# A change to a kernel

A Trainium2 kernel in Tile for eight cores. Each change is traced through the code before it is run; then its result is given, and at the end why.

## The inputs

From the reference program:

~~~python
D_MODEL = 1024
BATCH = 1
SEQ = 2048
DEPTH = 1
D_MIX = 2 * D_MODEL
D_POOL = D_MIX // 2
D_MLSTM = D_MIX - D_POOL
POOL_WINDOWS = (2, 4, 8, 16)
N_POOL_GROUPS = len(POOL_WINDOWS)
POOL_GROUP_DIM = D_POOL // N_POOL_GROUPS
N_HEADS = 4
HEAD_DIM = D_MLSTM // N_HEADS
QKV_BLOCK = 4
N_QKV_BLOCKS = D_MLSTM // QKV_BLOCK
CONV_WIDTH = 5
CHUNK = 128
N_DIRS = 2
EPS = 1e-6
NEG_INF = -1e30
kernel_name = "hymba_pool_mlstm_bidir_block"
_drawn_inputs = setup_float32
def setup_float32(seed: int = 0) -> dict:
    key = jax.random.key(0)
    ks = jax.random.split(key, 20)
    nrm = jax.random.normal
    f32 = jnp.float32
    x = nrm(ks[0], (BATCH, SEQ, D_MODEL), f32)
    norm_in_g = 1.0 + 0.1 * nrm(ks[1], (DEPTH, D_MODEL), f32)
    w_in = nrm(ks[2], (DEPTH, D_MODEL, 2 * D_MIX), f32) * D_MODEL ** -0.5
    pool_w = nrm(ks[3], (DEPTH, N_POOL_GROUPS, POOL_GROUP_DIM, POOL_GROUP_DIM), f32) * POOL_GROUP_DIM ** -0.5
    pool_scale = 1.0 + 0.1 * nrm(ks[4], (DEPTH, D_POOL), f32)
    conv_w = nrm(ks[5], (DEPTH, CONV_WIDTH, D_MLSTM), f32) * CONV_WIDTH ** -0.5
    conv_b = 0.01 * nrm(ks[6], (DEPTH, D_MLSTM), f32)
    w_q = nrm(ks[7], (DEPTH, N_QKV_BLOCKS, QKV_BLOCK, QKV_BLOCK), f32) * QKV_BLOCK ** -0.5
    w_k = nrm(ks[8], (DEPTH, N_QKV_BLOCKS, QKV_BLOCK, QKV_BLOCK), f32) * QKV_BLOCK ** -0.5
    w_v = nrm(ks[9], (DEPTH, N_QKV_BLOCKS, QKV_BLOCK, QKV_BLOCK), f32) * QKV_BLOCK ** -0.5
    w_gates = nrm(ks[10], (DEPTH, N_DIRS, 3 * D_MLSTM, 2 * N_HEADS), f32) * (3 * D_MLSTM) ** -0.5
    b_i = 0.1 * nrm(ks[11], (DEPTH, N_DIRS, N_HEADS), f32)
    b_f = jnp.linspace(3.0, 6.0, N_HEADS, dtype=f32) + 0.1 * nrm(ks[12], (DEPTH, N_DIRS, N_HEADS), f32)
    b_gates = jnp.concatenate([b_i, b_f], axis=-1)
    mh_norm_w = 1.0 + 0.1 * nrm(ks[13], (DEPTH, D_MLSTM), f32)
    skip_w = 1.0 + 0.1 * nrm(ks[14], (DEPTH, D_MLSTM), f32)
    w_out = nrm(ks[15], (DEPTH, D_MIX, D_MODEL), f32) * D_MIX ** -0.5
    norm_out_g = 1.0 + 0.1 * nrm(ks[16], (D_MODEL,), f32)
    return {"x": x, "norm_in_g": norm_in_g, "w_in": w_in, "pool_w": pool_w, "pool_scale": pool_scale,
            "conv_w": conv_w, "conv_b": conv_b, "w_q": w_q, "w_k": w_k, "w_v": w_v,
            "w_gates": w_gates, "b_gates": b_gates, "mh_norm_w": mh_norm_w, "skip_w": skip_w,
            "w_out": w_out, "norm_out_g": norm_out_g}
def setup_float32(seed=0):
    import zlib
    import numpy as np
    out = dict(_drawn_inputs(seed))
    spreads = {}
    factors = {'conv_b': 4.176}
    for name, (base, spread) in spreads.items():
        noise = np.random.default_rng([zlib.crc32(name.encode()), seed]).standard_normal(out[name].shape)
        drawn = base * np.exp(spread * noise) if base else spread * noise
        out[name] = __import__('jax').numpy.asarray(drawn.astype(out[name].dtype))
    for name, factor in factors.items():
        out[name] = (out[name] * factor).astype(out[name].dtype)
    return out
def setup_inputs():
    return {k: jnp.asarray(v).astype(jnp.bfloat16) for k, v in setup_float32(0).items()}
~~~

## The kernel

This version passes the check below.

~~~python
import concourse.tile as tile
from concourse import mybir, bass
from concourse.libnrt import (
    PhysicalAddress,
    get_dma_mask_from_physical,
    logical_to_physical_core_id,
)
from concourse.kernels.custom_comms.operand import DstId, remote_transfer
BF = mybir.dt.bfloat16
F32 = mybir.dt.float32
AF = mybir.ActivationFunctionType
OP = mybir.AluOpType
ET = mybir.EngineType
AX = mybir.AxisListType
WINDOWS = (2, 4, 8, 16)
EPS = 1e-6
NW = 9
POOL0, POOLZ, MX0, MZ0 = 0, 1024, 2048, 3072
def input_shard_spec():
    return {}
def ROW(j):
    return 32 * (j // 4) + j % 4
def _phys(arm):
    base = arm.logical - arm.logical % 8
    return [
        logical_to_physical_core_id(base + r, arm.node_id_4, trn_type="TRN2")
        for r in range(8)
    ]
def _masks(src, ph):
    taken, res = 0, [0] * 8
    order = sorted(
        range(8), key=lambda r: bin(get_dma_mask_from_physical(src, ph[r])).count("1")
    )
    for r in order:
        free = get_dma_mask_from_physical(src, ph[r]) & ~taken
        m = sum(1 << e for e in [e for e in range(16) if free >> e & 1][:2])
        assert bin(m).count("1") == 2
        taken |= m
        res[r] = m
    return res
def _to(ph, r):
    pa = PhysicalAddress.from_phys(ph[r])
    return [DstId(rid=pa.rid, pnc=pa.pnc)]
def kernel(tc, ins, outs):
    nc = tc.nc
    with (
        tc.sbuf_pool(name="sb", bufs=1) as sb,
        tc.sbuf_pool(name="rot", bufs=2) as rot,
        tc.psum_pool(name="ps", bufs=1) as ps,
    ):
        def T(shape, dt, name, tag=None):
            return sb.tile(shape, dt, name=name, tag=tag or name)
        scg = T([36, 8, 2], F32, "scg")
        Cr = [T([128, 8, 258], BF, f"Cr{k}") for k in range(2)]
        Cin = [T([128, 8, 258], BF, f"Cin{k}") for k in range(2)]
        gth = nc.dram_tensor("gth", (8, 2, 128, 1024), BF, kind="Internal")
        pid = nc.partition_id()
        with tc.collective(
            replica_groups=[list(range(8))],
            shared_outs=[scg[:], Cr[0][:], Cr[1][:], Cin[0][:], Cin[1][:], gth[:]],
            sems=8,
        ) as cc:
            with tc.manual_schedule(
                engines={ET.PE, ET.Activation, ET.DVE, ET.Pool, ET.SP}
            ):
                _body(tc, ins, outs[0], pid, sb, rot, ps, T, scg, Cr, Cin, gth, cc)
def _body(tc, ins, out, pid, sb, rot, ps, T, scg, Cr, Cin, gth, cc):
    nc = tc.nc
    V, S, G, PE = nc.vector, nc.scalar, nc.gpsimd, nc.tensor
    x = ins["x"][0]
    def mm_ps(name):
        return ps.tile([128, 512], F32, name=name, tag="mm", bufs=4)
    def p2_ps(name):
        return ps.tile([128, 2, 512], F32, name=name, tag="p2", bufs=2)
    S.preload_act_table_set("natural_log_exp_and_others")
    xt = T([128, 2, 1024], BF, "xt")
    xh = T([16, 1024], BF, "xh")
    prm = T([56, 128], BF, "prm")
    prm2 = T([24, 128], BF, "prm2")
    w4r = T([24, 512], BF, "w4r")
    wgr = T([48, 1024], BF, "wgr")
    brow = T([1, 4, 32], BF, "brow")
    idf = T([128, 128], F32, "idf")
    V.memset(idf[:], 1.0)
    V.memset(brow[:], 0.0)
    G.affine_select(out=idf[:], in_=idf[:], pattern=[[-1, 128]], compare_op=OP.is_equal,
                    fill=0.0, base=0, channel_multiplier=1)
    f16 = T([16, 8], F32, "f16")
    V.memset(f16[:], 1.0)
    V.memset(f16[0:8, 0:1], 0.0)
    G.affine_select(out=f16[:, 7:8], in_=f16[:, 7:8], pattern=[[0, 1]], compare_op=OP.is_ge,
                    fill=0.0, base=7, channel_multiplier=-1)
    nc.sync.dma_start(xt[:, 0, :], x[bass.ds(pid * 256, 128), :])
    nc.sync.dma_start(xt[:, 1, :], x[bass.ds(pid * 256 + 128, 128), :])
    nc.scalar.dma_start(xh[0:8, :], x[bass.ds((pid * 256 + 2040) % 2048, 8), :])
    nc.scalar.dma_start(xh[8:16, :], x[bass.ds((pid * 256 + 256) % 2048, 8), :])
    nc.sync.dma_start(prm[0:8, :], ins["norm_in_g"][0].rearrange("(a p) -> a p", p=128))
    nc.sync.dma_start(prm[8:48, :], ins["conv_w"][0].rearrange("j (a p) -> (j a) p", p=128))
    G.dma_start(prm[48:56, :], ins["conv_b"][0].rearrange("(a p) -> a p", p=128))
    for i, nm in enumerate(("w_q", "w_k", "w_v")):
        G.dma_start(w4r[8 * i : 8 * i + 8, :], ins[nm][0].rearrange("(a n) i o -> a (n i o)", n=32))
    w_in = ins["w_in"][0].rearrange("(k p) e -> p k e", p=128)
    wi = {}
    def load_wi(base, q):
        t = sb.tile([128, 8, 256], BF, name=f"wi{base}_{q}", tag="w", bufs=NW)
        nc.sync.dma_start(t[:], w_in[:, :, base + q * 256 : base + (q + 1) * 256])
        wi[base, q] = t
    for q in range(4):
        load_wi(MX0, q)
    G.dma_start(wgr[:], ins["w_gates"][0].rearrange("d (a p) g -> (d a) (p g)", p=128))
    G.dma_start(
        brow[:, :, 0:4].rearrange("p (k d) h -> p k d h", k=2),
        ins["b_gates"][:].rearrange("l d (k h) -> l k d h", k=2),
    )
    for i, nm in enumerate(("pool_scale", "mh_norm_w", "skip_w")):
        G.dma_start(prm2[8 * i : 8 * i + 8, :], ins[nm][0].rearrange("(a p) -> a p", p=128))
    for q in range(4):
        load_wi(POOL0, q)
    pw = T([128, 4, 2, 256], BF, "pw")
    nc.sync.dma_start(pw[:], ins["pool_w"][0].rearrange("g (c p) d -> p g c d", p=128))
    for base in (POOLZ, MZ0):
        for q in range(4):
            load_wi(base, q)
    wo = []
    for q in range(8):
        t = sb.tile([128, 2, 1024], BF, name=f"wo{q}", tag="w", bufs=NW)
        nc.sync.dma_start(
            t[:], ins["w_out"][0, q * 256 : (q + 1) * 256].rearrange("(k p) d -> p k d", p=128)
        )
        wo.append(t)
    go1 = T([128, 1024], BF, "go1")
    nc.sync.dma_start(go1[:], ins["norm_out_g"][:].partition_broadcast(128))
    idb = T([128, 128], BF, "idb")
    V.tensor_copy(idb[:], idf[:])
    epst = T([128, 1], F32, "epst")
    V.memset(epst[:], EPS)
    bm = T([128, 128], BF, "bm")
    V.memset(bm[:], 1.0)
    bmv = bm[:].rearrange("p (n o) -> p n o", o=4)
    G.affine_select(out=bmv, in_=bmv, pattern=[[-4, 32], [0, 4]], compare_op=OP.is_ge,
                    fill=0.0, base=0, channel_multiplier=1)
    G.affine_select(out=bmv, in_=bmv, pattern=[[4, 32], [0, 4]], compare_op=OP.is_ge,
                    fill=0.0, base=3, channel_multiplier=-1)
    ss = T([128, 3], F32, "ss")
    rs = T([128, 3], F32, "rs")
    ub = T([128, 2, 1024], BF, "ub", "t_ub")
    uh = T([16, 1024], BF, "uh")
    uT = T([128, 8, 272], BF, "uT")
    S.activation(ub[:, 0, :], xt[:, 0, :], AF.Square, accum_out=ss[:, 0:1])
    V.tensor_tensor_reduce(out=ub[:, 1, :], in0=xt[:, 1, :], in1=xt[:, 1, :], op0=OP.mult, op1=OP.add,
                           scale=1.0, scalar=0.0, accum_out=ss[:, 1:2])
    S.activation(rs[:, 0:1], ss[:, 0:1], AF.Ln, scale=1.0 / 1024, bias=epst[:])
    S.activation(rs[:, 0:1], rs[:, 0:1], AF.Exp, scale=-0.5)
    S.activation(rs[:, 1:2], ss[:, 1:2], AF.Ln, scale=1.0 / 1024, bias=epst[:])
    S.activation(rs[:, 1:2], rs[:, 1:2], AF.Exp, scale=-0.5)
    S.activation(uh[:], xh[:], AF.Square, accum_out=ss[0:16, 2:3])
    S.activation(rs[0:16, 2:3], ss[0:16, 2:3], AF.Ln, scale=1.0 / 1024, bias=epst[0:16, :])
    S.activation(rs[0:16, 2:3], rs[0:16, 2:3], AF.Exp, scale=-0.5)
    t = mm_ps("pct")
    tb = t[:].bitcast(BF)
    PE.transpose(tb[:, 0:56], prm[:], idb[0:56, 0:56])
    pc = T([128, 80], F32, "pc")
    V.tensor_copy(pc[:, 0:56], tb[:, 0:56])
    g_in, cb, psc, mhw, skw = pc[:, 0:8], pc[:, 48:56], pc[:, 56:64], pc[:, 64:72], pc[:, 72:80]
    dg = T([128, 8, 5, 128], BF, "dg", "t_dg")
    cwv = pc[:, 8:48].rearrange("p (j a) -> p a j", a=8)
    for a in range(8):
        G.affine_select(out=dg[:, a], in_=cwv[:, a].unsqueeze(2).broadcast_to([128, 5, 128]),
                        pattern=[[0, 5], [-1, 128]], compare_op=OP.is_equal, fill=0.0, base=0,
                        channel_multiplier=1)
    tr = [mm_ps("ut")[:].bitcast(BF).rearrange("p (a c) -> p a c", a=8) for r in range(2)]
    for r in range(2):
        V.tensor_scalar(ub[:, r, :], xt[:, r, :], rs[:, r : r + 1], None, OP.mult)
        for k in range(8):
            PE.transpose(tr[r][:, k, :], ub[:, r, k * 128 : k * 128 + 128], idb[:])
    V.tensor_tensor(uT[:, :, 8:136], tr[0], g_in.unsqueeze(2).broadcast_to([128, 8, 128]), OP.mult)
    for k in range(8):
        S.activation(uT[:, k, 136:264], tr[1][:, k, :], AF.Copy, scale=g_in[:, k : k + 1])
    S.preload_act_table_set("silu_and_others")
    fl16 = T([16, 1], F32, "fl16")
    V.tensor_copy(fl16[:], f16[:, bass.ds(pid, 1)])
    V.tensor_scalar(uh[:], xh[:], rs[0:16, 2:3], fl16[:], OP.mult, OP.mult)
    t = mm_ps("uht")
    trh = t[:].bitcast(BF)[:, 0:128].rearrange("p (a c) -> p a c", a=8)
    for k in range(8):
        PE.transpose(trh[:, k, :], uh[:, k * 128 : k * 128 + 128], idb[0:16, 0:16])
    gb8 = g_in.unsqueeze(2).broadcast_to([128, 8, 8])
    V.tensor_tensor(uT[:, :, 0:8], trh[:, :, 0:8], gb8, OP.mult)
    V.tensor_tensor(uT[:, :, 264:272], trh[:, :, 8:16], gb8, OP.mult)
    t = mm_ps("w4t")
    tb = t[:].bitcast(BF)
    w4v = w4r[:].rearrange("r (p o) -> r o p", o=4)
    for o in range(4):
        PE.transpose(tb[:, o * 24 : o * 24 + 24], w4v[:, o, :], idb[0:24, 0:24])
    w4 = T([128, 24, 4], BF, "w4")
    V.tensor_copy(w4[:].rearrange("p r o -> p o r"), tb[:, 0:96].rearrange("p (o r) -> p o r", o=4))
    BD = T([128, 3, 8, 128], BF, "BD", "t_bd")
    for i in range(3):
        V.tensor_tensor(
            BD[:, i].rearrange("p r (n o) -> p r n o", o=4),
            w4[:, 8 * i : 8 * i + 8].unsqueeze(2).broadcast_to([128, 8, 32, 4]),
            bmv.unsqueeze(1).broadcast_to([128, 8, 32, 4]),
            OP.mult,
        )
    onesb = T([1, 256], BF, "onesb")
    V.memset(onesb[:], 1.0)
    va = T([128, 2, 4, 258], BF, "va")
    V.memset(va[:, :, :, 256:257], 1.0)
    V.memset(va[:, :, :, 257:258], 0.0)
    Cl = [T([128, 8, 258], BF, f"Cl{k}") for k in range(2)]
    for k in range(2):
        V.memset(Cl[k][:, :, 257:258], 0.0)
    ones = T([36, 256], F32, "ones")
    V.memset(ones[:], 1.0)
    we = T([128, 16, 2, 2, 32], BF, "we", "t_we")
    V.memset(we[:], 0.0)
    mp = T([36, 9], F32, "mp")
    V.memset(mp[:, 0:1], 0.0)
    def proj(base, a, lo, hi):
        t = mm_ps("proj")
        w = wi[base, a // 2]
        for k in range(8):
            PE.matmul(t[:, 0 : hi - lo], lhsT=w[:, k, (a % 2) * 128 : (a % 2) * 128 + 128],
                      rhs=uT[:, k, lo:hi], start=(k == 0), stop=(k == 7))
        return t
    mx = T([128, 8, 260], BF, "mx", "t_mx")
    cT = T([128, 8, 256], BF, "cT")
    qT = T([128, 8, 256], BF, "qT")
    cr = T([128, 2, 1024], BF, "cr", "t_cr")
    BT = T([128, 3, 8, 128], BF, "BT", "t_bt")
    Mw = T([128, 8, 128], BF, "Mw")
    wg = T([128, 24, 2, 8], BF, "wg")
    wef = we[:].rearrange("p s k d h -> p s (k d h)")
    gps = p2_ps("gates")[:, 0, :]
    def mx_tile(a):
        t = proj(MX0, a, 6, 266)
        S.copy(mx[:, a, :], t[:, 0:260])
    def bt_tile(i):
        t = mm_ps("btt")
        tb = t[:].bitcast(BF).rearrange("p (a c) -> p a c", a=8)
        for a in range(8):
            PE.transpose(tb[:, a, :], BD[:, i, a, :], idb[:])
        S.copy(BT[:, i], tb)
    def conv_tile(a):
        t = mm_ps("conv")
        for j in range(5):
            PE.matmul(t[:, 0:256], lhsT=dg[:, a, j, :], rhs=mx[:, a, j : j + 256], start=(j == 0), stop=(j == 4))
        S.activation(cT[:, a, :], t[:, 0:256], AF.Silu, bias=cb[:, a : a + 1])
    def v_tile(a):
        t = mm_ps("vrow")
        for r in range(2):
            PE.matmul(t[:, r * 128 : r * 128 + 128], lhsT=mx[:, a, 2 + r * 128 : 130 + r * 128], rhs=BD[:, 2, a],
                      start=True, stop=True)
        V.tensor_copy(va[:, :, a // 2, (a % 2) * 128 : (a % 2) * 128 + 128],
                      t[:, 0:256].rearrange("p (r c) -> p r c", r=2))
    def c_tile(a):
        t = mm_ps("cq")
        tq = t[:, 256:512]
        PE.matmul(tq, lhsT=Mw[:, a], rhs=cT[:, a, :], start=True, stop=True)
        tb = t[:, 0:128].bitcast(BF).rearrange("p (r c) -> p r c", r=2)
        for r in range(2):
            PE.transpose(tb[:, r, :], cT[:, a, r * 128 : r * 128 + 128], idb[:])
        V.tensor_copy(qT[:, a, :], tq)
        V.tensor_copy(cr[:, :, a * 128 : a * 128 + 128], tb)
        if a == 0:
            PE.matmul(gps[:, 0:256], lhsT=brow[:].rearrange("p q h -> p (q h)"), rhs=onesb[:], start=True,
                      stop=False)
        PE.matmul(gps[:, 0:256], lhsT=wef[:, 8 + a], rhs=mx[:, a, 2:258], start=False, stop=False)
        PE.matmul(gps[:, 0:256], lhsT=wef[:, a], rhs=cT[:, a, :], start=False, stop=(a == 7))
    T1 = T([100, 256], F32, "T1")
    R = T([100, 512], BF, "R")
    G.memset(T1[:], 0.0)
    G.memset(R[:], 0.0)
    sel8 = T([128, 8], F32, "sel8")
    one4 = T([128, 4], F32, "one4")
    ftab = T([128, 2, 8], F32, "ftab")
    flg = T([128, 2], F32, "flg")
    corr = T([128, 4, 2, 8], F32, "corr")
    G.memset(sel8[:], 0.0)
    G.memset(one4[:], 1.0)
    for q in range(4):
        c = 4 * (q % 2)
        G.affine_select(out=sel8[32 * q : 32 * q + 32, c : c + 4], in_=one4[32 * q : 32 * q + 32, :],
                        pattern=[[-1, 4]], compare_op=OP.is_equal, fill=0.0, base=0,
                        channel_multiplier=1)
    G.memset(ftab[:], 1.0)
    G.memset(ftab[:, 0, 0:1], 0.0)
    G.memset(ftab[:, 1, 7:8], 0.0)
    G.tensor_copy(flg[:].unsqueeze(2), ftab[:, :, bass.ds(pid, 1)])
    selown = T([36, 128], F32, "selown")
    cnt = T([128, 2, 24], F32, "cnt")
    G.memset(cnt[:], 1.0)
    G.tensor_scalar(cnt[:, 0, 0:8], cnt[:, 0, 0:8], flg[:, 0:1], None, OP.mult)
    G.tensor_scalar(cnt[:, 1, 16:24], cnt[:, 1, 16:24], flg[:, 1:2], None, OP.mult)
    src, n = cnt, 24
    for g, w in enumerate(WINDOWS):
        h = w // 2
        n -= h
        d = T([128, 2, n], F32, f"cw{g}")
        G.tensor_tensor(d[:], src[:, :, 0:n], src[:, :, h : h + n], OP.add)
        st = 8 - (w - 1) // 2
        G.tensor_copy(corr[:, g, 0, :], d[:, 0, st : st + 8])
        G.tensor_copy(corr[:, g, 1, :], d[:, 1, st : st + 8])
        src = d
    selj = T([100, 8, 128], BF, "selj")
    G.tensor_copy(selj[:], sel8[0:100, :].unsqueeze(2).broadcast_to([100, 8, 128]))
    mx_tile(0)
    bt_tile(0)
    bt_tile(1)
    mx_tile(1)
    conv_tile(0)
    bt_tile(2)
    v_tile(0)
    t = mm_ps("wgt")
    tb = t[:].bitcast(BF)
    wgv = wgr[:].rearrange("r (p g) -> r g p", g=8)
    for g in range(8):
        PE.transpose(tb[:, g * 48 : g * 48 + 48], wgv[:, g, :], idb[0:48, 0:48])
    V.tensor_copy(wg[:].rearrange("p a d g -> p g d a"),
                  tb[:, 0:384].rearrange("p (g d a) -> p g d a", g=8, d=2))
    mx_tile(2)
    conv_tile(1)
    for hf in range(2):
        t = mm_ps("mw")
        for a in range(4):
            PE.matmul(t[:, a * 128 : a * 128 + 128], lhsT=BT[:, 0, 4 * hf + a], rhs=BT[:, 1, 4 * hf + a],
                      start=True, stop=True)
        S.mul(Mw[:, 4 * hf : 4 * hf + 4], t[:].rearrange("p (a c) -> p a c", a=4), 1.0 / 16.0)
    v_tile(1)
    t = mm_ps("wet")
    wgf = wg[:].rearrange("p a d g -> p a (d g)")
    for a in range(8):
        PE.matmul(t[:, a * 16 : a * 16 + 16], lhsT=BT[:, 0, a], rhs=wgf[:, a], start=True, stop=False)
        PE.matmul(t[:, a * 16 : a * 16 + 16], lhsT=BT[:, 1, a], rhs=wgf[:, 8 + a], start=False, stop=True)
    for a in range(8):
        PE.matmul(t[:, 128 + a * 16 : 144 + a * 16], lhsT=BT[:, 2, a], rhs=wgf[:, 16 + a], start=True, stop=True)
    tv = t[:, 0:256].rearrange("p (s d k h) -> p s k d h", s=16, d=2, k=2)
    for d in range(2):
        V.tensor_copy(we[:, :, :, d, 0:4], tv[:, :, :, d, :])
    for a in range(3, 8):
        mx_tile(a)
        conv_tile(a - 1)
        v_tile(a - 1)
        c_tile(a - 3)
    conv_tile(7)
    c_tile(5)
    v_tile(7)
    c_tile(6)
    c_tile(7)
    t = mm_ps("pc2")
    tb = t[:].bitcast(BF)
    PE.transpose(tb[:, 0:24], prm2[:], idb[0:24, 0:24])
    V.tensor_copy(pc[:, 56:80], tb[:, 0:24])
    V.reciprocal(corr[:], corr[:])
    for g, w in enumerate(WINDOWS):
        V.tensor_scalar(corr[:, g], corr[:, g], float(w), None, OP.mult)
    yT = T([128, 16, 256], BF, "yT")
    zp = T([128, 8, 256], BF, "zp", "t_we")
    zm = T([128, 8, 256], BF, "zm", "t_mx")
    pxs = {}
    wins = {}
    def pool_x(g):
        px = rot.tile([128, 2, 272], BF, name="px", tag="px", bufs=4)
        for c in range(2):
            t = proj(POOL0, 2 * g + c, 0, 272)
            S.copy(px[:, c, :], t[:, 0:272])
        pxs[g] = px
    def pool_win(g):
        px = pxs[g]
        src, n = px[:], 272
        for w in WINDOWS[: g + 1]:
            h = w // 2
            n -= h
            d = rot.tile([128, 2, 272], F32, name="win", tag="win", bufs=5)
            G.tensor_tensor(d[:, :, 0:n], src[:, :, 0:n], src[:, :, h : h + n], OP.add)
            src = d[:]
        w = WINDOWS[g]
        st = 8 - (w - 1) // 2
        for e in range(2):
            sl = src[:, :, st + 248 * e : st + 248 * e + 8]
            G.tensor_tensor(sl, sl, corr[:, g, e, :].unsqueeze(1).broadcast_to([128, 2, 8]), OP.mult)
        wins[g] = (src, st)
    def pool_pl(g):
        src, st = wins[g]
        px = pxs[g]
        w = WINDOWS[g]
        pl = rot.tile([128, 2, 256], BF, name="pl", tag="pl", bufs=4)
        V.scalar_tensor_tensor(pl[:], src[:, :, st : st + 256], 1.0 / w, px[:, :, 8:264], OP.mult, OP.subtract)
        return pl
    def pool_z(a):
        t = proj(POOLZ, a, 8, 264)
        S.activation(zp[:, a, :], t[:, 0:256], AF.Silu)
    def pool_mix(g, pl):
        for dt in range(2):
            a = 2 * g + dt
            t = mm_ps("mix")
            for c in range(2):
                PE.matmul(t[:, 0:256], lhsT=pw[:, g, c, dt * 128 : dt * 128 + 128], rhs=pl[:, c, :],
                          start=(c == 0), stop=(c == 1))
            V.scalar_tensor_tensor(yT[:, a, :], t[:, 0:256], psc[:, a : a + 1], zp[:, a, :], OP.mult, OP.mult)
    ab = T([36, 256], F32, "ab")
    lf = T([36, 256], F32, "lf")
    ig = T([36, 256], F32, "ig")
    Fr = T([36, 256], F32, "Fr")
    S.preload_act_table_set("natural_log_exp_and_others")
    S.activation(ab[:], gps[64:100, 0:256], AF.Abs)
    S.activation(ab[:], ab[:], AF.Exp, scale=-1.0)
    S.activation(ab[:], ab[:], AF.Ln, bias=1.0)
    V.tensor_copy(ig[:], gps[0:36, 0:256])
    V.scalar_tensor_tensor(lf[:], gps[64:100, 0:256], 0.0, ab[:], OP.min, OP.subtract)
    def scan2(o, d0, d1, init, op0, op1):
        for lo, hi, rev in ((0, 32, False), (32, 36, True)):
            f = (lambda t: t[lo:hi, ::-1]) if rev else (lambda t: t[lo:hi, :])
            ini = init if isinstance(init, float) else init[lo:hi, :]
            V.tensor_tensor_scan(f(o), f(d0), f(d1), ini, op0, op1)
    scan2(Fr, ones, lf, 0.0, OP.mult, OP.add)
    V.tensor_tensor(T1[0:36, :], ig[:], Fr[:], OP.subtract)
    sc = T([36, 2], F32, "sc")
    ng = T([36, 1], F32, "ng")
    V.tensor_reduce(sc[:, 1:2], T1[0:36, :], AX.X, OP.max)
    V.tensor_scalar(ng[:], sc[:, 1:2], -1.0, None, OP.mult)
    S.activation(T1[64:100, :], T1[0:36, :], AF.Exp, bias=ng[:])
    V.tensor_copy(sc[0:32, 0:1], Fr[0:32, 255:256])
    V.tensor_copy(sc[32:36, 0:1], Fr[32:36, 0:1])
    pool_x(0)
    pool_x(1)
    for arm in tc.SwitchCoreId([ET.Pool], n=256):
        ph = _phys(arm)
        me = arm.logical % 8
        ms = _masks(ph[me], ph)
        cc.remote_dma_fused([
            remote_transfer(dst_ids=_to(ph, r), dma_engine_mask=ms[r], remote_sem=cc.sems[0].sem,
                            src=sc[:], dst=scg[:, me, :])
            for r in range(8)
        ])
    cc.wait_inc(cc.sems[0], 16, acquire=[scg[:]])
    gw = T([128, 2, 100], F32, "gw")
    t = mm_ps("gwt")
    for r in range(2):
        PE.transpose(t[:, r * 100 : r * 100 + 100], T1[:, r * 128 : r * 128 + 128], idf[0:100, 0:100])
    V.tensor_copy(gw[:], t[:, 0:200].rearrange("p (r c) -> p r c", r=2))
    pool_win(0)
    pool_win(1)
    wvs, cls = {}, {}
    def cl_w(j):
        wv = rot.tile([128, 2, 258], BF, name="wv", tag="wv", bufs=9)
        for r in range(2):
            V.tensor_scalar(wv[:, r, :], va[:, r, j % 4, :], gw[:, r, 64 + ROW(j) : 65 + ROW(j)], None, OP.mult)
        wvs[j] = wv
    def cl_mm(j, dt):
        h = j % 4
        if j % 2 == 0:
            cls[0] = p2_ps("cl")
        t = cls[0]
        for r in range(2):
            PE.matmul(t[:, j % 2, 0:257], lhsT=cr[:, r, (2 * h + dt) * 128 : (2 * h + dt) * 128 + 128],
                      rhs=wvs[j][:, r, 0:257], start=(r == 0), stop=(r == 1))
    def cl_out(j, dt):
        (V.tensor_copy if dt and j in (3, 7) else S.copy)(Cl[dt][:, j - 1 : j + 1, 0:257], cls[0][:, :, 0:257])
    def cl_send(dt):
        for arm in tc.SwitchCoreId([ET.Pool], n=256):
            ph = _phys(arm)
            me = arm.logical % 8
            ms = _masks(ph[me], ph)
            cc.remote_dma_fused([
                remote_transfer(dst_ids=_to(ph, o), dma_engine_mask=ms[o], remote_sem=cc.sems[1 + dt].sem,
                                src=Cl[dt][:, o], dst=Cr[dt][:, me if o < 4 else 7 - me, :])
                for o in range(8)
            ])
        cc.wait_inc(cc.sems[1 + dt], 16, acquire=[Cr[dt][:]])
    for j in range(8):
        cl_w(j)
    for dt in range(2):
        for j in range(8):
            cl_mm(j, dt)
            if j % 2:
                cl_out(j, dt)
        cl_send(dt)
    V.tensor_copy(selown[:], sel8[0:36, bass.ds(pid, 1)].broadcast_to([36, 128]))
    scp = T([36, 2, 8], F32, "scp")
    V.tensor_copy(scp[0:32], scg[0:32].rearrange("p s k -> p k s"))
    V.tensor_copy(scp[32:36], scg[32:36, ::-1, :].rearrange("p s k -> p k s"))
    V.tensor_tensor_scan(mp[:, 1:9], scp[:, 1, :], scp[:, 0, :], 0.0, OP.max, OP.add)
    df = T([36, 8], F32, "df")
    dd = T([36, 16], F32, "dd")
    V.tensor_tensor(df[:], scp[:, 0, :], mp[:, 1:9], OP.subtract)
    V.tensor_tensor(dd[:, 0:8], mp[:, 0:8], df[:], OP.add)
    V.tensor_tensor(dd[:, 8:16], scp[:, 1, :], df[:], OP.add)
    wd = T([36, 16], F32, "wd")
    S.activation(wd[:], dd[:], AF.Exp)
    mi = T([36, 1], F32, "mi")
    V.tensor_copy(mi[0:32, :], mp[0:32, bass.ds(pid, 1)])
    V.tensor_copy(mi[32:36, :], mp[32:36, bass.ds(7 - pid, 1)])
    mr = T([36, 256], F32, "mr")
    scan2(mr, lf, ig, mi, OP.add, OP.max)
    Mr = T([36, 256], F32, "Mr")
    V.tensor_tensor(Mr[:], mr[:], Fr[:], OP.subtract)
    S.activation(R[0:36, 256:512], Mr[:], AF.Exp, scale=-1.0, bias=mi[:])
    V.tensor_copy(R[0:36, 0:256], Mr[:])
    V.tensor_tensor(R[64:100, 0:256], Mr[:], R[0:36, 0:256], OP.subtract)
    t = mm_ps("wbem")
    PE.matmul(t[:, 0:16], lhsT=selown[:], rhs=wd[:], start=True, stop=True)
    for r in range(2):
        PE.transpose(t[:, 16 + r * 36 : 52 + r * 36], mr[:, r * 128 : r * 128 + 128], idf[0:36, 0:36])
    wb = T([128, 16], F32, "wb")
    V.tensor_copy(wb[:], t[:, 0:16])
    em = T([128, 2, 36], F32, "em")
    S.activation(em[:], t[:, 16:88].rearrange("p (r c) -> p r c", r=2), AF.Exp, scale=-1.0)
    Pm = T([128, 8, 384], BF, "Pm", "t_bt")
    qs = T([128, 8, 2, 256], BF, "qs", "t_bd")
    def scores(h):
        sp = mm_ps("score")
        for r in range(2):
            for dt in range(2):
                PE.matmul(sp[:, r * 256 : r * 256 + 256], lhsT=cT[:, 2 * h + dt, r * 128 : r * 128 + 128],
                          rhs=qT[:, 2 * h + dt, :], start=(dt == 0), stop=(dt == 1))
        mb = p2_ps("mb")
        for d in range(2):
            PE.matmul(mb[:, d, :], lhsT=selj[:, 4 * d + h, :], rhs=R[:], start=True, stop=True)
        iw = rot.tile([128, 2, 256], BF, name="iw", tag="iw", bufs=2)
        S.copy(iw[:], mb[:, :, 256:512])
        for d in range(2):
            j = 4 * d + h
            D = rot.tile([128, 384], BF, name="D", tag="D", bufs=3)
            if d == 0:
                pieces = ((0, 0, 256, 0), (1, 256, 128, 128))
            else:
                pieces = ((0, 0, 128, 0), (1, 128, 256, 0))
            for r, o, n, t0 in pieces:
                S.activation(D[:, o : o + n], mb[:, d, t0 : t0 + n], AF.Exp, scale=-1.0,
                             bias=gw[:, r, ROW(j) : ROW(j) + 1])
            db = D[:].rearrange("p (b t) -> p b t", t=128)[:, 0:3:2, :]
            sg = 1 if d == 0 else -1
            G.affine_select(out=db, in_=db, pattern=[[0, 2], [sg, 128]], compare_op=OP.is_ge, fill=0.0,
                            base=0, channel_multiplier=-sg)
            V.tensor_tensor(qs[:, j], qT[:, 2 * h : 2 * h + 2, :],
                            iw[:, d].unsqueeze(1).broadcast_to([128, 2, 256]), OP.mult)
            for r, o, n, t0 in pieces:
                V.tensor_tensor(Pm[:, j, o : o + n], sp[:, r * 256 + t0 : r * 256 + t0 + n], D[:, o : o + n], OP.mult)
    Cst = T([128, 2, 8, 258], BF, "Cs", "t_dg")
    Cs = [Cst[:, k] for k in range(2)]
    for k in range(2):
        G.memset(Cs[k][:, 0, :], 0.0)
    def owner(dt):
        prev = None
        cas = {}
        for i in range(1, 7):
            cas[i] = rot.tile([128, 258], F32, name="ca", tag="wv", bufs=9)
            S.activation(cas[i][:], Cr[dt][:, i, :], AF.Copy, scale=wb[:, 8 + i : 9 + i])
        for i in range(7):
            P = rot.tile([128, 258], F32, name="P", tag="wv", bufs=9)
            if prev is None:
                V.tensor_scalar(P[:], Cr[dt][:, 0, :], wb[:, 8:9], None, OP.mult)
            else:
                V.scalar_tensor_tensor(P[:], prev[:], wb[:, i : i + 1], cas[i][:], OP.mult, OP.add)
            G.tensor_copy(Cs[dt][:, i + 1, :], P[:])
            prev = P
        for arm in tc.SwitchCoreId([ET.Pool], n=256):
            ph = _phys(arm)
            me = arm.logical % 8
            ms = _masks(ph[me], ph)
            cc.remote_dma_fused([
                remote_transfer(dst_ids=_to(ph, r), dma_engine_mask=ms[r], remote_sem=cc.sems[3 + dt].sem,
                                src=Cs[dt][:, r if me < 4 else 7 - r, :], dst=Cin[dt][:, me])
                for r in range(8)
            ])
        cc.wait_inc(cc.sems[3 + dt], 16, acquire=[Cin[dt][:]])
    pool_x(2)
    scores(0)
    scores(1)
    pool_x(3)
    owner(0)
    scores(2)
    owner(1)
    scores(3)
    S.preload_act_table_set("silu_and_others")
    pool_win(2)
    pool_win(3)
    for g in range(4):
        pool_z(2 * g)
        pool_z(2 * g + 1)
        pls = pool_pl(g)
        pool_mix(g, pls)
    zw = T([128, 8, 256], BF, "zw")
    ckz = T([128, 8, 256], BF, "ckz", "t_ub")
    for a in range(8):
        t = proj(MZ0, a, 8, 264)
        S.activation(zm[:, a, :], t[:, 0:256], AF.Silu)
        V.tensor_scalar(zw[:, a, :], zm[:, a, :], mhw[:, a : a + 1], None, OP.mult)
        V.scalar_tensor_tensor(ckz[:, a, :], cT[:, a, :], skw[:, a : a + 1], zm[:, a, :], OP.mult, OP.mult)
    S.preload_act_table_set("natural_log_exp_and_others")
    og = T([128, 2, 1024], BF, "og", "t_cr")
    ops = {}
    def oproj(tt, e):
        tl = slice(tt * 128, tt * 128 + 128)
        if tt not in ops:
            ops[tt] = [mm_ps("op"), mm_ps("op")]
            for nn in range(2):
                cs = slice(nn * 512, nn * 512 + 512)
                PE.matmul(ops[tt][nn][:], lhsT=idb[:], rhs=xt[:, tt, cs], start=True, stop=False)
        for nn in range(2):
            cs = slice(nn * 512, nn * 512 + 512)
            PE.matmul(ops[tt][nn][:], lhsT=yT[:, e, tl], rhs=wo[e // 2][:, e % 2, cs], start=False, stop=(e == 15))
    def oproj_nn(tt, nn):
        tl = slice(tt * 128, tt * 128 + 128)
        cs = slice(nn * 512, nn * 512 + 512)
        for e in range(8, 16):
            PE.matmul(ops[tt][nn][:], lhsT=yT[:, e, tl], rhs=wo[e // 2][:, e % 2, cs], start=False, stop=(e == 15))
    def head_mm(tt, h):
        a = p2_ps("acc")
        for d in range(2):
            j = 4 * d + h
            if d == 0:
                blk = [(0, tt * 128)] + ([(1, 256)] if tt == 1 else [])
            else:
                blk = ([(0, 0)] if tt == 0 else []) + [(1, 128 + tt * 128)]
            for i, (r, o) in enumerate(blk):
                PE.matmul(a[:, d, 0:257], lhsT=Pm[:, j, o : o + 128], rhs=va[:, r, h, 0:257],
                          start=(i == 0), stop=False)
            for dt in range(2):
                PE.matmul(a[:, d, 0:257], lhsT=qs[:, j, dt, tt * 128 : tt * 128 + 128], rhs=Cin[dt][:, j, 0:257],
                          start=False, stop=(dt == 1))
        return a
    def head_den(u):
        tt, h = units[u]
        a = accs[u]
        rd = rot.tile([128, 2], F32, name="rd", tag="rd", bufs=4)
        V.tensor_tensor(rd[:], a[:, :, 256], em[:, tt, h : h + 33 : 32], OP.max)
        V.scalar_tensor_tensor(rd[:], a[:, :, 256], -1.0, rd[:], OP.mult, OP.max)
        V.reciprocal(rd[:], rd[:])
        hh = rot.tile([128, 256], F32, name="hh", tag="hh", bufs=3)
        S.activation(hh[:], a[:, 0, 0:256], AF.Copy, scale=rd[:, 0:1])
        hhs[u] = hh, rd
    def head_sum(u):
        hh, rd = hhs[u]
        V.scalar_tensor_tensor(hh[:], accs[u][:, 1, 0:256], rd[:, 1:2], hh[:], OP.mult, OP.add)
        st = rot.tile([128, 6], F32, name="st", tag="st", bufs=2)
        mv = rot.tile([128, 2], F32, name="mv", tag="mv", bufs=3)
        V.bn_stats(st[:], hh[:])
        V.bn_aggr(mv[:], st[:])
        rsd = rot.tile([128, 1], F32, name="rsd", tag="rsd", bufs=3)
        S.activation(rsd[:], mv[:, 1:2], AF.Ln, bias=epst[:])
        S.activation(rsd[:], rsd[:], AF.Exp, scale=-0.5)
        hns[u] = mv, rsd
    def head_hn(u):
        mv, rsd = hns[u]
        nm = rot.tile([128, 1], F32, name="nm", tag="nm", bufs=3)
        V.scalar_tensor_tensor(nm[:], mv[:, 0:1], -1.0, rsd[:], OP.mult, OP.mult)
        hn = rot.tile([128, 256], BF, name="hn", tag="hn", bufs=3)
        S.activation(hn[:], hhs[u][0][:], AF.Identity, scale=rsd[:], bias=nm[:])
        t = mm_ps("hnt")
        tb = t[:, 0:128].bitcast(BF).rearrange("p (c t) -> p c t", c=2)
        for c in range(2):
            PE.transpose(tb[:, c, :], hn[:, c * 128 : c * 128 + 128], idb[:])
        hts[u] = tb
    def head_out(u):
        tt, h = units[u]
        tl = slice(tt * 128, tt * 128 + 128)
        ym = rot.tile([128, 2, 128], BF, name="ym", tag="ym", bufs=2)
        V.tensor_tensor(ym[:], hts[u], zw[:, 2 * h : 2 * h + 2, tl], OP.mult)
        V.tensor_tensor(yT[:, 8 + 2 * h : 10 + 2 * h, tl], ym[:], ckz[:, 2 * h : 2 * h + 2, tl], OP.add)
    def final(tt):
        op = ops[tt]
        s2 = rot.tile([128, 2], F32, name="s2", tag="s2", bufs=2)
        jk = rot.tile([128, 512], BF, name="jk", tag="jk", bufs=2)
        for nn in range(2):
            S.activation(jk[:], op[nn][:], AF.Square, accum_out=s2[:, nn : nn + 1])
        rf = rot.tile([128, 1], F32, name="rf", tag="rf", bufs=2)
        V.tensor_tensor(rf[:], s2[:, 0:1], s2[:, 1:2], OP.add)
        S.activation(rf[:], rf[:], AF.Ln, scale=1.0 / 1024, bias=epst[:])
        S.activation(rf[:], rf[:], AF.Exp, scale=-0.5)
        for nn in range(2):
            cs = slice(nn * 512, nn * 512 + 512)
            V.scalar_tensor_tensor(og[:, tt, cs], op[nn][:], rf[:], go1[:, cs], OP.mult, OP.mult)
        for sem, lo, hi in ((5, 0, 128),) if tt == 0 else ((6, 0, 64), (7, 64, 128)):
            for arm in tc.SwitchCoreId([ET.Pool], n=256):
                ph = _phys(arm)
                me = arm.logical % 8
                if me:
                    cc.remote_dma_fused([
                        remote_transfer(dst_ids=_to(ph, 0),
                                        dma_engine_mask=get_dma_mask_from_physical(ph[me], ph[0]),
                                        remote_sem=cc.sems[sem].sem, src=og[lo:hi, tt, :],
                                        dst=gth[me, tt, lo:hi])
                    ])
                else:
                    n_in = sum(bin(get_dma_mask_from_physical(ph[r], ph[0])).count("1") for r in range(1, 8))
                    cc.wait_inc(cc.sems[sem], n_in, acquire=[gth[:, tt, lo:hi]])
    units = [(tt, h) for tt in range(2) for h in range(4)]
    accs, hhs, hns, hts = {}, {}, {}, {}
    for u in range(11):
        if u < 8:
            accs[u] = head_mm(*units[u])
            oproj(0, 2 * u)
            oproj(0, 2 * u + 1)
        if 0 <= u - 1 < 8:
            head_sum(u - 1)
        if 0 <= u - 2 < 8:
            head_hn(u - 2)
        if u < 8:
            head_den(u)
        if 0 <= u - 3 < 8:
            head_out(u - 3)
        if u == 7:
            final(0)
            for e in range(8):
                oproj(1, e)
    oproj_nn(1, 0)
    oproj_nn(1, 1)
    final(1)
    ow = out[0].rearrange("(r h p) c -> r h p c", h=2, p=128)
    for arm in tc.SwitchCoreId([ET.SP], n=256):
        if arm.logical % 8 == 0:
            for tt in range(2):
                nc.sync.dma_start(ow[0, tt], og[:, tt, :])
                for lo, hi in ((0, 128),) if tt == 0 else ((0, 64), (64, 128)):
                    nc.sync.dma_start(ow[1:8, tt, lo:hi], gth[1:8, tt, lo:hi])
~~~

## The check

Each version is built for the chip and then run in the instruction-level simulator with its race detector on. The run must end, and the outputs must be finite and agree with the reference within bounds. A version can fail by a data race, a semaphore race, a deadlock, NaN or inf, wrong values, a read of memory that it has not written, or a refusal by the build. The simulator fills memory that was never written with NaN and refuses most reads of bytes that still belong to an earlier tile. Tile gives a tile its slot at its first write; tiles of one tag take their slots in the order in which the code first writes them, while other ready work may be reordered; a deadlock over slots is found when the kernel is built.

## Change 1, to the kernel above

~~~diff
--- before.py
+++ after.py
@@ -359,12 +359,12 @@
     zm = T([128, 8, 256], BF, "zm", "t_mx")
     pxs = {}
     wins = {}
-    def pool_x(g):
-        px = rot.tile([128, 2, 272], BF, name="px", tag="px", bufs=4)
-        for c in range(2):
-            t = proj(POOL0, 2 * g + c, 0, 272)
-            S.copy(px[:, c, :], t[:, 0:272])
-        pxs[g] = px
+    def pool_x(a):
+        g, c = a // 2, a % 2
+        if c == 0:
+            pxs[g] = rot.tile([128, 2, 272], BF, name="px", tag="px", bufs=4)
+        t = proj(POOL0, a, 0, 272)
+        S.copy(pxs[g][:, c, :], t[:, 0:272])
     def pool_win(g):
         px = pxs[g]
         src, n = px[:], 272
@@ -422,8 +422,8 @@
     S.activation(T1[64:100, :], T1[0:36, :], AF.Exp, bias=ng[:])
     V.tensor_copy(sc[0:32, 0:1], Fr[0:32, 255:256])
     V.tensor_copy(sc[32:36, 0:1], Fr[32:36, 0:1])
-    pool_x(0)
-    pool_x(1)
+    for a in range(3):
+        pool_x(a)
     for arm in tc.SwitchCoreId([ET.Pool], n=256):
         ph = _phys(arm)
         me = arm.logical % 8
@@ -439,6 +439,7 @@
     for r in range(2):
         PE.transpose(t[:, r * 100 : r * 100 + 100], T1[:, r * 128 : r * 128 + 128], idf[0:100, 0:100])
     V.tensor_copy(gw[:], t[:, 0:200].rearrange("p (r c) -> p r c", r=2))
+    pool_x(3)
     pool_win(0)
     pool_win(1)
     wvs, cls = {}, {}
@@ -456,7 +457,7 @@
             PE.matmul(t[:, j % 2, 0:257], lhsT=cr[:, r, (2 * h + dt) * 128 : (2 * h + dt) * 128 + 128],
                       rhs=wvs[j][:, r, 0:257], start=(r == 0), stop=(r == 1))
     def cl_out(j, dt):
-        (V.tensor_copy if dt and j in (3, 7) else S.copy)(Cl[dt][:, j - 1 : j + 1, 0:257], cls[0][:, :, 0:257])
+        (V.tensor_copy if j == 5 else S.copy)(Cl[dt][:, j - 1 : j + 1, 0:257], cls[0][:, :, 0:257])
     def cl_send(dt):
         for arm in tc.SwitchCoreId([ET.Pool], n=256):
             ph = _phys(arm)
@@ -476,6 +477,9 @@
             if j % 2:
                 cl_out(j, dt)
         cl_send(dt)
+    for a in range(4, 8):
+        pool_x(a)
+    pool_win(2)
     V.tensor_copy(selown[:], sel8[0:36, bass.ds(pid, 1)].broadcast_to([36, 128]))
     scp = T([36, 2, 8], F32, "scp")
     V.tensor_copy(scp[0:32], scg[0:32].rearrange("p s k -> p k s"))
@@ -565,22 +569,15 @@
                 for r in range(8)
             ])
         cc.wait_inc(cc.sems[3 + dt], 16, acquire=[Cin[dt][:]])
-    pool_x(2)
-    scores(0)
-    scores(1)
-    pool_x(3)
-    owner(0)
-    scores(2)
-    owner(1)
-    scores(3)
     S.preload_act_table_set("silu_and_others")
-    pool_win(2)
-    pool_win(3)
     for g in range(4):
         pool_z(2 * g)
         pool_z(2 * g + 1)
-        pls = pool_pl(g)
-        pool_mix(g, pls)
+        if g < 3:
+            pool_mix(g, pool_pl(g))
+        if g < 2:
+            owner(g)
+    pool_win(3)
     zw = T([128, 8, 256], BF, "zw")
     ckz = T([128, 8, 256], BF, "ckz", "t_ub")
     for a in range(8):
@@ -588,6 +585,7 @@
         S.activation(zm[:, a, :], t[:, 0:256], AF.Silu)
         V.tensor_scalar(zw[:, a, :], zm[:, a, :], mhw[:, a : a + 1], None, OP.mult)
         V.scalar_tensor_tensor(ckz[:, a, :], cT[:, a, :], skw[:, a : a + 1], zm[:, a, :], OP.mult, OP.mult)
+    pool_mix(3, pool_pl(3))
     S.preload_act_table_set("natural_log_exp_and_others")
     og = T([128, 2, 1024], BF, "og", "t_cr")
     ops = {}
@@ -621,44 +619,54 @@
                 PE.matmul(a[:, d, 0:257], lhsT=qs[:, j, dt, tt * 128 : tt * 128 + 128], rhs=Cin[dt][:, j, 0:257],
                           start=False, stop=(dt == 1))
         return a
-    def head_den(u):
-        tt, h = units[u]
-        a = accs[u]
-        rd = rot.tile([128, 2], F32, name="rd", tag="rd", bufs=4)
-        V.tensor_tensor(rd[:], a[:, :, 256], em[:, tt, h : h + 33 : 32], OP.max)
-        V.scalar_tensor_tensor(rd[:], a[:, :, 256], -1.0, rd[:], OP.mult, OP.max)
-        V.reciprocal(rd[:], rd[:])
-        hh = rot.tile([128, 256], F32, name="hh", tag="hh", bufs=3)
-        S.activation(hh[:], a[:, 0, 0:256], AF.Copy, scale=rd[:, 0:1])
-        hhs[u] = hh, rd
-    def head_sum(u):
-        hh, rd = hhs[u]
-        V.scalar_tensor_tensor(hh[:], accs[u][:, 1, 0:256], rd[:, 1:2], hh[:], OP.mult, OP.add)
-        st = rot.tile([128, 6], F32, name="st", tag="st", bufs=2)
-        mv = rot.tile([128, 2], F32, name="mv", tag="mv", bufs=3)
-        V.bn_stats(st[:], hh[:])
-        V.bn_aggr(mv[:], st[:])
-        rsd = rot.tile([128, 1], F32, name="rsd", tag="rsd", bufs=3)
-        S.activation(rsd[:], mv[:, 1:2], AF.Ln, bias=epst[:])
-        S.activation(rsd[:], rsd[:], AF.Exp, scale=-0.5)
-        hns[u] = mv, rsd
-    def head_hn(u):
-        mv, rsd = hns[u]
-        nm = rot.tile([128, 1], F32, name="nm", tag="nm", bufs=3)
-        V.scalar_tensor_tensor(nm[:], mv[:, 0:1], -1.0, rsd[:], OP.mult, OP.mult)
-        hn = rot.tile([128, 256], BF, name="hn", tag="hn", bufs=3)
-        S.activation(hn[:], hhs[u][0][:], AF.Identity, scale=rsd[:], bias=nm[:])
-        t = mm_ps("hnt")
-        tb = t[:, 0:128].bitcast(BF).rearrange("p (c t) -> p c t", c=2)
-        for c in range(2):
-            PE.transpose(tb[:, c, :], hn[:, c * 128 : c * 128 + 128], idb[:])
-        hts[u] = tb
-    def head_out(u):
-        tt, h = units[u]
-        tl = slice(tt * 128, tt * 128 + 128)
-        ym = rot.tile([128, 2, 128], BF, name="ym", tag="ym", bufs=2)
-        V.tensor_tensor(ym[:], hts[u], zw[:, 2 * h : 2 * h + 2, tl], OP.mult)
-        V.tensor_tensor(yT[:, 8 + 2 * h : 10 + 2 * h, tl], ym[:], ckz[:, 2 * h : 2 * h + 2, tl], OP.add)
+    def step(u):
+        u0 = u if 0 <= u < 8 else None
+        u1 = u - 1 if 0 <= u - 1 < 8 else None
+        u2 = u - 2 if 0 <= u - 2 < 8 else None
+        u3 = u - 3 if 0 <= u - 3 < 8 else None
+        if u2 is not None:
+            mv, rsd = hns[u2]
+            nm = rot.tile([128, 1], F32, name="nm", tag="nm", bufs=3)
+            V.scalar_tensor_tensor(nm[:], mv[:, 0:1], -1.0, rsd[:], OP.mult, OP.mult)
+            hn = rot.tile([128, 256], BF, name="hn", tag="hn", bufs=3)
+            S.activation(hn[:], hhs[u2][0][:], AF.Identity, scale=rsd[:], bias=nm[:])
+            t = mm_ps("hnt")
+            tb = t[:, 0:128].bitcast(BF).rearrange("p (c t) -> p c t", c=2)
+            for c in range(2):
+                PE.transpose(tb[:, c, :], hn[:, c * 128 : c * 128 + 128], idb[:])
+            hts[u2] = tb
+        if u1 is not None:
+            hh, rd = hhs[u1]
+            V.scalar_tensor_tensor(hh[:], accs[u1][:, 1, 0:256], rd[:, 1:2], hh[:], OP.mult, OP.add)
+        if u0 is not None:
+            tt, h = units[u]
+            a = accs[u]
+            rd0 = rot.tile([128, 2], F32, name="rd", tag="rd", bufs=4)
+            V.tensor_tensor(rd0[:], a[:, :, 256], em[:, tt, h : h + 33 : 32], OP.max)
+        if u1 is not None:
+            st = rot.tile([128, 6], F32, name="st", tag="st", bufs=2)
+            V.bn_stats(st[:], hh[:])
+        if u0 is not None:
+            V.scalar_tensor_tensor(rd0[:], a[:, :, 256], -1.0, rd0[:], OP.mult, OP.max)
+        if u3 is not None:
+            tt3, h3 = units[u3]
+            tl = slice(tt3 * 128, tt3 * 128 + 128)
+            ym = rot.tile([128, 2, 128], BF, name="ym", tag="ym", bufs=2)
+            V.tensor_tensor(ym[:], hts[u3], zw[:, 2 * h3 : 2 * h3 + 2, tl], OP.mult)
+        if u0 is not None:
+            V.reciprocal(rd0[:], rd0[:])
+            hh0 = rot.tile([128, 256], F32, name="hh", tag="hh", bufs=3)
+            S.activation(hh0[:], a[:, 0, 0:256], AF.Copy, scale=rd0[:, 0:1])
+            hhs[u] = hh0, rd0
+        if u1 is not None:
+            mv = rot.tile([128, 2], F32, name="mv", tag="mv", bufs=3)
+            V.bn_aggr(mv[:], st[:])
+            rsd = rot.tile([128, 1], F32, name="rsd", tag="rsd", bufs=3)
+            S.activation(rsd[:], mv[:, 1:2], AF.Ln, bias=epst[:])
+            S.activation(rsd[:], rsd[:], AF.Exp, scale=-0.5)
+            hns[u1] = mv, rsd
+        if u3 is not None:
+            V.tensor_tensor(yT[:, 8 + 2 * h3 : 10 + 2 * h3, tl], ym[:], ckz[:, 2 * h3 : 2 * h3 + 2, tl], OP.add)
     def final(tt):
         op = ops[tt]
         s2 = rot.tile([128, 2], F32, name="s2", tag="s2", bufs=2)
@@ -688,25 +696,26 @@
                     cc.wait_inc(cc.sems[sem], n_in, acquire=[gth[:, tt, lo:hi]])
     units = [(tt, h) for tt in range(2) for h in range(4)]
     accs, hhs, hns, hts = {}, {}, {}, {}
+    fill = {
+        0: [(0, 0), (0, 1)], 1: [(0, 2), (0, 3)], 2: [(0, 4), (0, 5)], 3: [(0, 6), (0, 7)],
+        4: [(0, 8), (0, 9), (0, 10), (0, 11)], 5: [(0, 12), (0, 13)], 6: [(0, 14), (0, 15)],
+        7: [(1, e) for e in range(5)], 8: [(1, 5), (1, 6), (1, 7), (1, 8), (1, 9)],
+        9: [(1, 10), (1, 11)], 10: [(1, 12), (1, 13)],
+    }
+    scores(0)
+    scores(1)
     for u in range(11):
         if u < 8:
             accs[u] = head_mm(*units[u])
-            oproj(0, 2 * u)
-            oproj(0, 2 * u + 1)
-        if 0 <= u - 1 < 8:
-            head_sum(u - 1)
-        if 0 <= u - 2 < 8:
-            head_hn(u - 2)
-        if u < 8:
-            head_den(u)
-        if 0 <= u - 3 < 8:
-            head_out(u - 3)
-        if u == 7:
+        if u < 2:
+            scores(u + 2)
+        step(u)
+        for tt, e in fill[u]:
+            oproj(tt, e)
+        if u == 6:
             final(0)
-            for e in range(8):
-                oproj(1, e)
-    oproj_nn(1, 0)
-    oproj_nn(1, 1)
+    oproj(1, 14)
+    oproj(1, 15)
     final(1)
     ow = out[0].rearrange("(r h p) c -> r h p c", h=2, p=128)
     for arm in tc.SwitchCoreId([ET.SP], n=256):
~~~

### Trace

1. The diff, hunk by hunk.
- `pool_x` takes one 128-row block `a` instead of a group: tag `px` (4 slots), one `mm` bank per call.
- `pool_x(0..2)` come before the `sc` exchange, `pool_x(3)` after `gw`.
- `cl_out`: V copies for `j == 5`, S for the rest; `p2` tiles, `Cl`.
- `pool_x(4..7)` and `pool_win(2)` come after the two `cl_send`; tags `px`, `win`.
- The `scores` calls leave the middle; `owner(0)`, `owner(1)` move into the pool loop, `pool_win(3)` after it; tags `wv`, `win`, sems 3 and 4.
- `pool_mix(3, pool_pl(3))` follows the `MZ0` projections.
- `head_den`, `head_sum`, `head_hn`, `head_out` become `step(u)`, interleaved on V; tags `rd`, `hh`, `st`, `mv`, `rsd`, `nm`, `hn`, `ym`, `mm`.
- The last loop gets a `fill` table; `scores(0)`, `scores(1)` precede it, `scores(2)`, `scores(3)` run inside it; tags `mm`, `p2`, `iw`, `D`.

2. Is every `px` written before it is read? Call a=0 makes `pxs[0]`, a=2 `pxs[1]`, a=4 `pxs[2]`, a=6 `pxs[3]`, and the odd call fills `c` = 1. `pool_win(1)` follows `pool_x(3)`, `pool_win(2)` follows a=5, `pool_win(3)` follows a=7. Four tiles fit four slots. Each `proj` spans 272 of 512 fp32 columns, one bank. Closed.

3. Does `win` with 5 slots hold? g=0 uses 1 tile, g=1 uses 2, g=2 uses 3. When `pool_win(2)` runs, the results of g=0 and g=1 are live and the first g=1 tile is dead, so three slots are free for three tiles. `pool_win(3)` needs 4 and follows `pool_pl(0..2)`, whose V reads free the earlier results. The earlier instructions on Pool that those reads need, among them finished windows, the exchanges and the G copies into `Cs`, do not wait for `pool_win(3)`. Closed.

4. Does the V copy in `cl_out` race? It reads a `p2` tile of two banks after both of its matmul groups and writes fp32 to bf16 `Cl` columns 0:257; column 257 was memset. The send takes `src=Cl[dt][:, o]`, a tracked read. VectorE may read PSUM. Closed.

5. Does `owner` lack an input in its new place? `wb` is written before it, `Cr` is acquired in `cl_send`, `Cs` slice 0 is memset by G before the calls. `wv`: 8 weight tiles are dead after `cl_mm`; six `cas` plus P0, P1, P2 fill nine, and P3 reuses P0 or cas1, both dead once the second and later chain steps and the G copy have run. S writes all six `cas` first and needs no later P. The waits on sems 3 and 4 keep separate semaphores and 16 increments each (8 senders times 2 engines). Closed.

6. Do the `fill` entries read `yT` too early? Head rows 8, 9 for tt=0 come from unit 0 in `step(3)`, and (0,8), (0,9) are in fill 4. Rows 10, 11 come in `step(4)`, before fill 4. Rows 12, 13 come in `step(5)`, fill 5; rows 14, 15 in `step(6)`, fill 6, then `final(0)`. For tt=1, unit 4 comes in `step(7)` and is read in fill 8; unit 7 comes in `step(10)`, before the trailing `oproj(1, 14)`. Each accumulator starts with the identity product and stops at e=15, last in order. `ops[1]` is made in fill 7, after `final(0)` frees two banks. Closed.

7. Do names in `step` collide? `mv, rsd` of u2 are consumed before the u1 branch rebinds them; `hh` belongs to u1 and `hh0` to u0. Three `hh` slots cover u, u-1, u-2, with u-2 read by `hn` before `hh0` is written. Two `hnt` banks plus two `op` banks make four `mm`: at u=3 `hnt(1)` is written while `hnt(0)` waits for `ym`. Closed.

8. How many `p2` tiles are live in the last loop? The tag has `bufs=2`, two banks each. Before the loop `mb0` and `mb1` take slots A and B; their readers are `S.copy(iw...)` and the S exponentials, all earlier in the code.
- u=0: `head_mm` writes acc0 into A. `scores(2)` writes `mb2` into B. `step(0)` reads acc0 for `rd0` and `hh0`, but half 1, `accs[u1][:, 1, 0:256]`, is read only in `step(1)`. acc0 stays live.
- u=1: `accs[u] = head_mm(*units[u])` writes acc1 into B after `mb2` is finished. Then `scores(u + 2)` is `scores(3)`, whose `mb = p2_ps("mb")` needs a third tile. acc0 holds A until `step(1)`, acc1 holds B until `step(2)`, and `step(1)` stands after `scores(3)`.

9. Can mb3 nevertheless get slot A? Its first matmul needs the release of acc0, whose last reader is `V.scalar_tensor_tensor(hh[:], accs[u1][:, 1, 0:256], ...)` in `step(1)`. Ahead of that on V stand the V lines of `scores(3)`: `V.tensor_tensor(qs[:, j], qT..., iw[:, d]...)`. `iw` comes from `S.copy(iw[:], mb[:, :, 256:512])`, which reads mb3. Thus mb3 waits for the V line of `step(1)`; that line waits behind the `qs` product; the product waits for `iw`; `iw` waits for mb3. The `Pm` products depend on `D`, also from mb3.

10. Might V take the `step(1)` line first? Its data are ready: acc0 is complete, `rd` and `hh` come from `step(0)`. Free reordering of ready work would break the circle. The code, however, opens `tc.manual_schedule(engines={ET.PE, ET.Activation, ET.DVE, ET.Pool, ET.SP})`, naming DVE among the engines whose order is taken from the code, and the Trainium skill's PSUM page says the VectorE queue is strict FIFO. If DVE keeps code order, the circle is certain on every timing. The semantics of `manual_schedule` are not printed, so some doubt remains.

11. Did the earlier code have this third tile? There all four `scores` came before the first `head_mm`. At u only acc u-1 and acc u were live, and `head_sum(u-1)` on V waited for nothing that needed a third slot. The excess arises from the move alone. At u=2 and later no `mb` is made, so u=1 is the only place.

12. Weighing: steps 2 to 7 close on slots and order. Step 9 gives a slot cycle through PE, ScalarE and VectorE, met when the schedule is built, before any value is computed. No race, unwritten read or illegal operand competes with it. The forecast is a deadlock over the two `p2` slots at `scores(3)`, with the reordering question as the remaining chance of a pass.

Verdict before the run: it deadlocks (chance of passing: 17 in 100).

### Result

The version deadlocked.

~~~text
concourse.bass_interp.DeadlockException: Deadlock detected!
Tile mb_2610 (needed by I-2611, InstMatmult from kernel.py::523) is waiting for a slot of tag 'p2' of pool 'ps' (bufs=2); all of that tag's slots are held by acc_2551, acc_2597.
If the tiles on a line above must be live at the same time, raise bufs= for their tag or give some of them another tag.
Core 0, ins I-2612, InstMatmult from kernel.py::523 deadlocked waiting for instruction I-2611, InstMatmult from kernel.py::523 to start in instruction I-2612
Core 0, ins I-2614, InstTensorCopy from kernel.py::525 deadlocked waiting for instruction I-2611, InstMatmult from kernel.py::523 to complete in instruction I-2614
Core 0, ins I-2614, InstTensorCopy from kernel.py::525 deadlocked waiting for instruction I-2612, InstMatmult from kernel.py::523 to complete in instruction I-2614
Core 0, ins I-2616, InstActivation from kernel.py::534 deadlocked waiting for instruction I-2611, InstMatmult from kernel.py::523 to complete in instruction I-2616
Core 0, ins I-2616, InstActivation from kernel.py::534 deadlocked waiting for instruction I-2612, InstMatmult from kernel.py::523 to complete in instruction I-2616
Core 0, ins I-2616, InstActivation from kernel.py::534 deadlocked waiting for instruction I-2614, InstTensorCopy from kernel.py::525 to start in instruction I-2616
Core 0, ins I-2617, InstActivation from kernel.py::534 deadlocked waiting for instruction I-2614, InstTensorCopy from kernel.py::525 to start in instruction I-2617
Core 0, ins I-2617, InstActivation from kernel.py::534 deadlocked waiting for in
~~~

## Trying a fix

Steps 8 and 9 found this: mb_2610 is mb3 of `scores(3)`, acc_2551 and acc_2597 are units 0 and 1, I-2611 its line 523 matmul, I-2614 the `iw` copy. The message is cut. The repair must issue `scores(u + 2)` before `head_mm`.

~~~diff
--- before.py
+++ after.py
@@ -706,8 +706,8 @@
     scores(1)
     for u in range(11):
+        if u < 2:
+            scores(u + 2)
         if u < 8:
             accs[u] = head_mm(*units[u])
-        if u < 2:
-            scores(u + 2)
         step(u)
         for tt, e in fill[u]:
~~~

At u=1, `mb3` takes the slot that `mb2` left while acc0 keeps the other. ScalarE's `iw` copy and exponentials free it for acc1, and no reader of `mb3` needs acc1. Unit u still finds its `Pm` and `qs` written. The mm tag peaks at two `op` banks plus one score, later two `hnt`. No tile or byte is added. The remaining risk is a fault hidden in the moved exchanges or `fill`, which the slot counts make unlikely. Chance of passing: 87 in 100.

The patched version passed the check.

The run confirms that with `scores(u + 2)` ahead of `head_mm` the build finds slots and the check passes; it was not run on a chip. The patch cures the fault. "Must" is too strong: `scores(3)` after `step(1)` also lets acc0 go first. The swap at u=0 was not needed and puts `head_mm(0)` behind `scores(2)` on TensorE. At u=1 acc1 now waits for the ScalarE readers of `mb3`.

## Why change 1 failed

The rule that decides the case comes from the code: `p2` has `bufs=2`, and a third tile gets a slot only if the last reader of an earlier one does not stand, in an engine's fixed order, behind work that needs the third. The order is that of `tc.manual_schedule`. Before the change all four `scores` calls came before the first `head_mm`, so no `mb` was asked for while two acc tiles were live.

On a chip. The build stops while the instructions are being ordered, so no program exists and nothing reaches a chip.

The trace in hindsight. The forecast was right. Steps 8 and 9 decided it, and they hold: the first counted the tiles against the slots, the second followed the wait back to VectorE. Step 10 left a doubt about `tc.manual_schedule`, whose code is not printed; the deadlock settles it for this case, since VectorE did not run the `step(1)` line ahead.

To carry over. When a call that takes a tile of a rotating tag is moved, count the live tiles of that tag at its new place. If they fill all the slots, check that the last readers of at least one of them can run without the new tile: they must not wait, by data or by an engine's fixed order, for work that needs it.
